# A change to a kernel

A Trainium2 kernel in Tile for eight cores. Each change is traced through the code before it is run; then its result is given, and at the end why.

## The inputs

From the reference program:

~~~python
D_MODEL = 1024
BATCH = 1
SEQ = 1024
DEPTH = 2
N_A = DEPTH // 2
N_B = DEPTH - N_A
MEM_LEN = 256
MEM_HEADS = 4
MEM_DH = D_MODEL // (2 * MEM_HEADS)
MEM_WIDTH = MEM_HEADS * MEM_DH
GLA_HEADS = 4
GLA_DV = D_MODEL // (2 * GLA_HEADS)
GLA_DK = GLA_DV // 2
GLA_QK = GLA_HEADS * GLA_DK
GLA_V = GLA_HEADS * GLA_DV
GLA_RANK = 16
GLA_TAU = 16.0
GLA_CHUNK = 64
NSA_HEADS = 8
NSA_GROUPS = 2
NSA_HPG = NSA_HEADS // NSA_GROUPS
NSA_DH = D_MODEL // (2 * NSA_HEADS)
NSA_WIDTH = NSA_HEADS * NSA_DH
KV_WIDTH = NSA_GROUPS * NSA_DH
CMP_BLOCK = 32
CMP_STRIDE = 16
CMP_HIDDEN = 256
SEL_BLOCK = 64
SEL_TOPN = 16
WINDOW = 512
Q_BLOCK = 128
FFN_DIM = ((8 * D_MODEL // 3 + 127) // 128) * 128
CONV_WIDTH = 3
EPS = 1e-6
A_PROJ = 2 * GLA_QK + 2 * GLA_V + GLA_RANK + MEM_WIDTH
B_PROJ = NSA_WIDTH + 3 * NSA_HEADS + MEM_WIDTH
SHARED_KV_PROJ = 6 * KV_WIDTH
kernel_name = 'yoco_gla_nsa_hybrid'
F32 = jnp.float32
~~~

The reference program's inputs, by name, type and shape, before any split over the cores:

~~~text
x: bfloat16 [1, 1024, 1024]
mem: bfloat16 [1, 256, 1024]
g_mix: bfloat16 [2, 1024]
g_ffn: bfloat16 [2, 1024]
g_mem: bfloat16 [2, 1024]
w_mem_kv: bfloat16 [2, 1024, 1024]
w_up: bfloat16 [2, 1024, 5632]
conv_w: bfloat16 [2, 3, 2816]
conv_b: bfloat16 [2, 2816]
w_down: bfloat16 [2, 2816, 1024]
a_w_in: bfloat16 [1, 1024, 2064]
a_w_alpha: bfloat16 [1, 16, 256]
a_b_alpha: bfloat16 [1, 256]
a_g_head: bfloat16 [1, 128]
a_w_out: bfloat16 [1, 1024, 1024]
g_kv: bfloat16 [1024]
w_kv: bfloat16 [1024, 768]
pe_k: bfloat16 [32, 64]
pe_v: bfloat16 [32, 64]
w_ck1: bfloat16 [2048, 256]
w_ck2: bfloat16 [256, 64]
w_cv1: bfloat16 [2048, 256]
w_cv2: bfloat16 [256, 64]
b_w_in: bfloat16 [1, 1024, 1048]
b_w_out: bfloat16 [1, 1024, 1024]
g_final: bfloat16 [1024]
~~~

## The kernel

This version passes the check below. Parts that the changes do not touch are left out, as marked.

~~~python
import math
import numpy as np
import ml_dtypes
import concourse.bass as bass
from concourse import mybir
# ... lines 6 to 11 stand in the diff
G8 = [list(range(8))]
NEG = -1e30
EPS = 1e-6
# ... lines 15 to 71 left out
def kernel(tc, ins, outs):
# ... lines 73 to 82 left out
    MT = [(0, 128), (128, 128), (256, 96)]
# ... lines 84 to 89 left out
    ):
        def psum(name, dt=F32, n=512):
            return pp.tile([128, n], dt, name=name, tag="ps")
        def big(name, shape, tag="u", bufs=6, dt=HF):
            return bp.tile(shape, dt, name=name, tag=tag, bufs=bufs)
        def load(dst, src, eng=None):
            return (eng or nc.sync).dma_start(out=dst, in_=src)
# ... lines 97 to 101 left out
        vecA = ctile("vecA", [36, 128])
        nc.gpsimd.memset(vecA[:], 0.0)
        grow = ctile("grow", [16, 128])
        load(grow[:], ins["g_mix"].rearrange("l (k p) -> (l k) p", p=128), nc.scalar)
        xt = [big(f"xt{H}", [128, 4, 1024], dt=BF) for H in range(2)]
        xr = ins["x"][0].rearrange("(h i p) d -> h p i d", h=2, p=128)
        for i2 in range(2):
            load(xt[0][:, 2 * i2:2 * i2 + 2, :], xr[0][:, 2 * i2:2 * i2 + 2, :])
        walpha = ctile("walpha", [16, 128])
        load(walpha[:, 0:64], ins["a_w_alpha"][0], nc.scalar)
# ... lines 112 to 117 stand in the diff
        load(wA[:, :, 256:320], awin[:, :, bass.ds(pid * 64 + 1024, 64)])
        load(wA[:, :, 0:64], awin[:, :, bass.ds(hh * 64, 64)])
        load(wA[:, :, 64:128], awin[:, :, bass.ds(hh * 64 + 256, 64)])
        small = ctile("small", [128, 16], F32)
        load(small[:], tab["small"][:])
# ... lines 123 to 129 stand in the diff
        wM = [big(f"wM{l}", [128, 8, 192], dt=BF) for l in range(2)]
        def load_wm(l):
            src = ins["w_mem_kv"][l].rearrange("(k p) c -> p k c", p=128)
# ... lines 133 to 139 left out
        load(vec[67:68, 0:64], ins["a_g_head"][:])
        wO = []
        for l, nm in ((0, "a_w_out"), (1, "b_w_out")):
# ... lines 143 to 153 left out
        for mt, (o, m) in enumerate(MT):
# ... lines 155 to 160 left out
        ones = ctile("ones", [128, 128])
# ... lines 162 to 165 left out
        halfc = cp.tile([128, 8], F32, name="halfc")
# ... lines 167 to 173 left out
        for H in range(2):
# ... lines 175 to 178 left out
        for H in range(2):
# ... lines 180 to 193 left out
        ps = psum("ps_g", BF, 1024)
# ... lines 195 to 198 left out
        def vecA_prep():
            ps = psum("ps_g2", BF, 1024)
            nc.tensor.transpose(ps[:, 0:36], vecA[:], ident[0:36, 0:36])
            nc.vector.tensor_copy(vecAf[:], ps[:, 0:36])
            nc.vector.tensor_scalar(vecAf[:, 33:34], vecAf[:, 32:33], -1.0, None, ALU.mult)
        def vec_prep():
            ps = psum("ps_g3", BF, 1024)
            nc.tensor.transpose(ps[:, 0:80], vec[:], ident[0:80, 0:80])
            nc.vector.tensor_copy(vecf[:], ps[:, 0:80])
            nc.vector.tensor_scalar(vecf[:, 70:76], vecf[:, 44:50], 0.5, None, ALU.mult)
        balf, nbalf, gheadf, gfin = vecAf[:, 32:33], vecAf[:, 33:34], vecf[0:64, 67:68], vecf[:, 68:69]
        def after(insts, ref):
            for t in insts:
                tc.add_manual_dep(t.ins, ref.ins.name, mybir.DependencyInfo(mybir.DependencyClass.Sync, mybir.DependencyReason.DATA))
        def load_ffn(l, ref=None):
# ... lines 214 to 217 left out
            wd = wp.tile([128, 3, 8, 128], BF, name=f"wd{l}", tag="wd")
            dsrc = ins["w_down"][l].rearrange("(r c) d -> c r d", r=8)
            for mt, (o, m) in enumerate(MT):
                ld.append(load(wd[0:m, mt, :, :], dsrc[o:o + m, :, :]))
            if ref is not None:
                after(ld, ref)
            return wu, wd
        def build_dg(l):
            dg = wp.tile([128, 3, 3, 128], BF, name=f"dg{l}", tag="dg")
            for mt, (o, m) in enumerate(MT):
                for j in range(3):
                    c = 26 + mt * 6 + l * 3 + j
# ... lines 230 to 238 stand in the diff
            nc.vector.tensor_tensor(hl[:, 1, :], s4[:], hl[:, 0, :], ALU.subtract)
            ps = psum("ps_sbc")
            for i in range(4):
                for e in range(2):
                    nc.tensor.matmul(ps[:, i * 128:(i + 1) * 128], lhsT=hl[:, e, i:i + 1].broadcast_to([128, 128]), rhs=ident[:], start=e == 0, stop=e == 1)
            sb = kp.tile([128, 512], F32, name="sbc", bufs=3)
            nc.scalar.copy(sb[:], ps[:])
            return sb
        memT = big("memT", [128, 8, 256])
        memn = big("memn", [128, 2, 1024])
# ... lines 249 to 255 stand in the diff
            for i in range(2):
                nc.vector.tensor_scalar(memn[:, i, :], memt[:, i, :], msc[:, i:i + 1], None, ALU.mult)
        def mem_prep():
            for i in range(2):
                ps = psum("ps_mt", HF, 1024)
                for k in range(8):
                    nc.tensor.transpose(ps[:, k * 128:(k + 1) * 128], memn[:, i, k * 128:(k + 1) * 128], identh[:])
                nc.scalar.copy(memT[:, :, i * 128:(i + 1) * 128], ps[:].rearrange("p (k t) -> p k t", k=8))
        def mem_kv(l):
            wg = wM[l][:].bitcast(HF)
            for k in range(8):
                nc.vector.tensor_scalar(wg[:, k, :], wM[l][:, k, :], vecAf[:, l * 8 + k:l * 8 + k + 1], None, ALU.mult)
            ps = psum("ps_mk")
            for k in range(8):
                nc.tensor.matmul(ps[:, 0:256], lhsT=wg[:, k, 0:128], rhs=memT[:, k, :], start=k == 0, stop=k == 7)
            mkT = cp.tile([128, 256], HF, name=f"mkT{l}")
            nc.vector.tensor_copy(mkT[:], ps[:, 0:256])
            mv = cp.tile([128, 2, 65], HF, name=f"mv{l}")
            nc.vector.memset(mv[:], 1.0)
            ps = psum("ps_mv")
            for i in range(2):
                for k in range(8):
                    nc.tensor.matmul(ps[:, i * 64:(i + 1) * 64], lhsT=memT[:, k, i * 128:(i + 1) * 128], rhs=wg[:, k, 128:192], start=k == 0, stop=k == 7)
            nc.vector.tensor_copy(mv[:, :, 0:64], ps[:, 0:128].rearrange("p (i c) -> p i c", i=2))
            return mkT, mv
        xg0, sbc0, s0 = [], [], []
# ... lines 282 to 288 stand in the diff
                    nc.vector.tensor_tensor_reduce(out=junk[:], in0=xt[H][:, i, :], in1=xt[H][:, i, :], op0=ALU.mult, op1=ALU.add, scale=1.0, scalar=0.0, accum_out=st[:, i:i + 1])
            s4 = cp.tile([128, 4], F32, name=f"s0_{H}")
            rsqrt(s4[:], st[:], 1.0 / 1024, 4)
            xg = big(f"xg0_{H}", [128, 8, 512], "xg", 3)
            for kk in range(4):
                ps = psum("ps_xT", BF, 1024)
# ... lines 295 to 298 left out
                for k2 in range(2):
                    k = kk * 2 + k2
                    if k2 == 0:
                        nc.vector.tensor_scalar(xg[:, k, :], ps[:, 0:512], gmixf[:, k:k + 1], None, ALU.mult)
                    else:
                        nc.scalar.activation(xg[:, k, :], ps[:, 512:1024], ACT.Copy, scale=gmixf[:, k:k + 1])
            s0.append(s4)
            xg0.append(xg)
        def x_prep2(H):
# ... lines 308 to 314 stand in the diff
                ps = psum("ps_ms")
                for i in range(2):
                    q = j * 2 + i
                    nc.tensor.matmul(ps[:, i * 256:(i + 1) * 256], lhsT=mqT[:, q * 128:(q + 1) * 128], rhs=mkT[:], start=True, stop=True)
                nc.vector.tensor_reduce(nm[:, 2 * j:2 * j + 2], ps[:].rearrange("p (i m) -> p i m", i=2), AX.X, ALU.max, negate=True)
            nmb = kp.tile([128, 4], BF, name="nmb_m")
            nc.vector.tensor_copy(nmb[:], nm[:])
            return nmb
        def mem_p2(mqT, mkT, nmb):
# ... lines 324 to 332 stand in the diff
                nc.tensor.matmul(ps[:], lhsT=ones[0:1, :], rhs=nmr[:], start=False, stop=True)
                nc.scalar.activation(pt[:, i, :], ps[:], ACT.Exp, scale=128 ** -0.5)
            return pt
        def mem_p3(pt, mv):
            ps = psum("ps_mo")
            pv = ps[:, 0:260].rearrange("p (q d) -> p q d", q=4)
            for q in range(4):
                for i in range(2):
                    nc.tensor.matmul(pv[:, q, :], lhsT=pt[:, i, q * 128:(q + 1) * 128], rhs=mv[:, i, :], start=i == 0, stop=i == 1)
            rc = kp.tile([128, 4, 1], F32, name="rc_m")
            nc.vector.reciprocal(rc[:], pv[:, :, 64:65])
            ob = kp.tile([128, 4, 64], HF, name="ob_m")
            nc.vector.tensor_tensor(ob[:], pv[:, :, 0:64], rc[:].broadcast_to([128, 4, 64]), ALU.mult)
            return ob
        def mem_t(ob, ps):
            for q in range(4):
                nc.tensor.matmul(ps[64:128, q * 128:(q + 1) * 128], lhsT=ob[:, q, :], rhs=identh[:], start=True, stop=True)
        def gather(dst, src, stream):
            with tc.collective(replica_groups=G8, shared_outs=[dst], sems=1, stream=stream) as cc:
                (recv,) = cc.sems
                inc = cc.remote_dma_broadcast_einops(dst, src, remote_sem=recv, repeat="R p f -> S p R f")
                cc.wait_inc(recv, inc, acquire=[dst])
        class Sent:
# ... lines 356 to 398 stand in the diff
        def gla(H):
            xg, s4 = xg0[H], s0[H]
# ... lines 401 to 429 stand in the diff
            Fk = kp.tile([64, 8, 1], F32, name="Fk")
            nc.scalar.activation(Fk[:], lm[:], ACT.Exp, scale=1.0 / 16)
            Mq = kp.tile([64, 8, 1], F32, name="Mq")
            nc.scalar.activation(Mq[:], b3[0:64, :, 31:32], ACT.Exp, scale=1.0 / 16)
# ... lines 434 to 443 stand in the diff
            nc.vector.tensor_tensor(qi[:].rearrange("p (c t) -> p c t", t=64), qt[:].rearrange("p (c t) -> p c t", t=64), Mq[:].broadcast_to([64, 8, 64]), ALU.mult)
            yield
            ps_v = psum("ps_v")
# ... lines 447 to 453 stand in the diff
            nc.vector.tensor_tensor(vt[:, :, 64:128], pv4[:, :, bass.ds(voth, 1), :].rearrange("p i o e -> p i (o e)"), sb4, ALU.mult)
# ... lines 455 to 468 stand in the diff
                nc.tensor.transpose(ps_kt[:, i * 64:(i + 1) * 64], kh[:, i * 128:(i + 1) * 128], ident[0:64, 0:64])
            kht = kp.tile([128, 4, 64], BF, name="kht")
            nc.scalar.copy(kht[:], ps_kt[:, 0:256].rearrange("p (i d) -> p i d", i=4))
            ps_a = psum("ps_a")
            for i in range(4):
                nc.tensor.matmul(ps_a[:, i * 128:(i + 1) * 128], lhsT=kt[:, i * 128:(i + 1) * 128], rhs=qt[:, i * 128:(i + 1) * 128], start=True, stop=True)
            nc.vector.copy_predicated(attb[H][:], gmask[:], ps_a[:])
            kvs = [psum(f"ps_kv{j}") for j in range(2)]
            for i in range(4):
                for j in range(2):
                    nc.tensor.matmul(kvs[j][0:64, i * 128:(i + 1) * 128], lhsT=kht[64 * j:64 * j + 64, i, :], rhs=vt[64 * j:64 * j + 64, i, :], start=True, stop=True)
            Sb = kp.tile([64, 8, 128], HF, name="Sb", bufs=1)
            if H == 1:
                nc.scalar.copy(Sb[:, 0, :], Sst[:, 8, :])
            for c in range(8):
                src = 8 if (H == 1 and c == 0) else c
                i, j = c // 2, c % 2
                nc.vector.scalar_tensor_tensor(Sst[:, c + 1, :], Sst[:, src, :], Dc[:, c, :], kvs[j][0:64, i * 128:(i + 1) * 128], ALU.mult, ALU.add)
            if H == 0:
                nc.scalar.copy(Sb[:, 0:4, :], Sst[:, 0:4, :])
            else:
# ... lines 490 to 495 stand in the diff
                nc.tensor.matmul(ps_o[:, i * 128:(i + 1) * 128], lhsT=vt[:, i, :], rhs=attb[H][:, i * 128:(i + 1) * 128], start=True, stop=False)
# ... lines 497 to 516 stand in the diff
            gather(omg[:], om[:], f"o{H}")
            omgs[0, H] = omg
        xcur = []
        def x_own():
            for H in range(2):
                ps = psum("ps_xo", BF, 1024)
                for i in range(4):
                    nc.tensor.transpose(ps[:, i * 128:(i + 1) * 128], xo[:, H * 4 + i, :], ident[:])
# ... lines 525 to 541 stand in the diff
        refs = {}
        ugs = {}
        def ffn_up(l, H, h, W):
            wu, wd, dg = W
            def evac_a(mt):
                o, m = MT[mt]
                a = kp.tile([128, 514], HF, name="a_s")
                if H == 0:
# ... lines 550 to 564 stand in the diff
                o, m = MT[mt]
                a, bs = a_s[mt], b_s[mt]
# ... lines 567 to 573 stand in the diff
                u = u2[H] if mt == 2 else kp.tile([128, 512], HF, name="u_s", bufs=3)
                refs["u", l, H, mt] = nc.vector.scalar_tensor_tensor(u[0:m, :], psc[0:m, :], vecf[0:m, 44 + cc:45 + cc], bs[0:m, :], ALU.add, ALU.mult)
                g = big(f"ug{l}{H}{mt}", [128, 8, 512])
                gather(g[:], u[:], f"u{H}{mt}")
                ugs[l, H, mt] = g
            pa, pb, a_s, b_s = {}, {}, {}, {}
            for mt, (o, m) in enumerate(MT):
                pa[mt] = psum("ps_ua")
                proj(pa[mt], wu, o, m, h.xg)
# ... lines 583 to 585 left out
                yield
                pb[mt] = psum("ps_ub")
                proj(pb[mt], wu, 352 + o, m, h.xg)
                if mt == 0:
                    scales(h)
                    evac_a(0)
                evac_b(mt)
# ... lines 593 to 602 stand in the diff
            wkv = ins["w_kv"].rearrange("(k p) c -> p k c", p=128)
            masks = ctile("masks", [128, 4, 128], BF, "t3")
            load(masks[:], tab["masks"][:])
            cmask = ctile("cmask", [128, 8, 64], BF, "t4")
            load(cmask[:], tab["cmask"][:])
            cmaskT = ctile("cmaskT", [64, 1024], BF, "t1")
# ... lines 609 to 613 left out
            wc1 = cp.tile([128, 32, 64], BF, name="wc1", tag="t2")
            load(wc1[0:64], ins["w_ck1"].rearrange("(j d) c -> d j c", d=64))
            load(wc1[64:128], ins["w_cv1"].rearrange("(j d) c -> d j c", d=64))
            wc2 = cp.tile([128, 4, 64], BF, name="wc2")
            load(wc2[0:64], ins["w_ck2"].rearrange("(r p) d -> p r d", p=64))
            load(wc2[64:128], ins["w_cv2"].rearrange("(r p) d -> p r d", p=64))
            pe = kp.tile([32, 128], BF, name="pe", bufs=1)
            load(pe[:, 0:64], ins["pe_k"][:])
            load(pe[:, 64:128], ins["pe_v"][:])
            for pos, idx in ((0, 2), (64, 4), (128, 0), (192, 1), (256, 3), (320, 5)):
                load(wB[:, :, pos:pos + 64], wkv[:, :, bass.ds(grp * 64 + idx * 128, 64)])
            bwin = ins["b_w_in"][0].rearrange("(k p) c -> p k c", p=128)
            load(wB[:, :, 384:387], bwin[:, :, bass.ds(pid * 3 + 512, 3)])
            load(wB[:, :, 392:456], bwin[:, :, bass.ds(pid * 64, 64)])
# ... lines 628 to 645 stand in the diff
                ps = psum("ps_peb")
                for j in range(32):
                    nc.tensor.matmul(ps[r0:r0 + 64, 0:1], lhsT=wc1[r0:r0 + 64, j, :], rhs=peT[r0:r0 + 64, j:j + 1], start=j == 0, stop=j == 31)
                nc.vector.tensor_copy(pebias[r0:r0 + 64, :], ps[r0:r0 + 64, 0:1])
            L1["pebias"] = pebias
            L1["kcvc"] = cp.tile([128, 1024], HF, name="kcvc", tag="t0")
        def nsa(H, h):
            wB, wc1, wc2, masks, cmask, cmaskT, pebias = (L1[k] for k in ("wBh", "wc1", "wc2", "masks", "cmask", "cmaskT", "pebias"))
            kcvc = L1["kcvc"]
            xg = h.xg
            cs = slice(H * 512, H * 512 + 512)
            om = kp.tile([128, 512], HF, name="om")
# ... lines 658 to 662 left out
            sbc, s4 = h.sbc, h.s4
# ... lines 664 to 671 left out
            n0, nn = (0, 31) if H == 0 else (31, 32)
# ... lines 673 to 682 left out
            g1 = kp.tile([128, 32], F32, name="g1")
# ... lines 684 to 690 left out
            gather(hg[:], hs[:], f"h{H}")
            gl = kp.tile([128, 4, 3], F32, name="gl")
            for i2 in range(2):
                ps = psum("ps_vv")
                pv = ps[:, 0:264].rearrange("p (i c) -> p i c", i=2)
                for i in range(2):
                    tt = i2 * 2 + i
                    for k in range(8):
                        nc.tensor.matmul(pv[:, i, 0:131], lhsT=xg[:, k, tt * 128:(tt + 1) * 128], rhs=wB[:, k, 256:387], start=k == 0, stop=k == 7)
                kt0 = H * 4 + i2 * 2
                sc = s4[:, i2 * 2:i2 * 2 + 2].unsqueeze(2)
                for br in range(2):
                    nc.vector.tensor_tensor(Vp[:, kt0:kt0 + 2, br, 0:64], pv[:, :, br * 64:br * 64 + 64], sc.broadcast_to([128, 2, 64]), ALU.mult)
# ... lines 704 to 714 stand in the diff
            for qq in range(4):
                qi = H * 4 + qq
                ql = qp[0:68, qi * 128:(qi + 1) * 128]
                for seg in range(qi // 4 + 1):
                    k0, k1 = seg * 4, min(qi + 1, seg * 4 + 4)
                    n = (k1 - k0) * 128
                    ps = psum("ps_s1")
                    diag = k1 == qi + 1
# ... lines 723 to 725 left out
                    nc.vector.tensor_reduce(mx[:, 0, qq, seg:seg + 1], ps[:, 0:n], AX.X, ALU.max)
                lo = max(0, qi - 4)
                segs = [(lo, qi + 1)] if qi < 4 else [(lo, qi), (qi, qi + 1)]
                for si, (k0, k1) in enumerate(segs):
                    n = (k1 - k0) * 128
                    ps = psum("ps_w1")
                    diag = k1 == qi + 1
                    low = qi >= 4 and k0 == lo
                    nc.tensor.matmul(ps[:, 0:n], lhsT=ql, rhs=kp_w[0:68, k0 * 128:k1 * 128], start=True, stop=not (diag or low))
                    if diag:
                        nc.tensor.matmul(ps[:, n - 128:n], lhsT=ident[:], rhs=masks[:, 0, :], start=False, stop=True)
                    if low:
# ... lines 738 to 743 stand in the diff
            ps = psum("ps_kc2")
            for r in range(4):
                nc.tensor.matmul(ps[0:64, 0:32], lhsT=wc2[0:64, r, :], rhs=hsel[0:64, r, :], start=r == 0, stop=r == 3)
            nc.vector.tensor_copy(kp_c[0:64, c0:c0 + 32], ps[0:64, 0:32])
# ... lines 748 to 750 left out
            nc.vector.tensor_copy(vcp[c0:c0 + 32, 0:64], ps[0:32, 0:64])
            nk = 32 * (H + 1)
            ps = psum("ps_c1")
            for qq in range(4):
                qi = H * 4 + qq
                nc.tensor.matmul(ps[:, qq * nk:(qq + 1) * nk], lhsT=qp[0:68, qi * 128:(qi + 1) * 128], rhs=kp_c[0:68, 0:nk], start=True, stop=False)
                nc.tensor.matmul(ps[:, qq * nk:(qq + 1) * nk], lhsT=ident[:], rhs=cmask[:, qi, 0:nk], start=False, stop=True)
            nc.vector.tensor_reduce(mx[:, 2, :, 0], ps[:, 0:4 * nk].rearrange("p (q n) -> p q n", q=4), AX.X, ALU.max)
            nm = kp.tile([128, 4, 3], F32, name="nm")
            nc.vector.tensor_reduce(nm[:].rearrange("p q b -> p b q"), mx[:], AX.X, ALU.max, negate=True)
            nc.vector.tensor_tensor(nm[:, :, 2], nm[:, :, 2], small[:, 2 + H * 4:6 + H * 4], ALU.mult)
            nmb = kp.tile([128, 4, 3], BF, name="nmb")
            nc.vector.tensor_copy(nmb[:], nm[:])
            pt_m = mem_p2(mqT, mk[1][0], nmb_m)
            ps = psum("ps_nm")
            for qq in range(4):
                nc.tensor.matmul(ps[0:3, qq * 128:(qq + 1) * 128], lhsT=nmb[:, qq, :], rhs=ident[:], start=True, stop=True)
            nc.scalar.copy(qp[96:99, cs], ps[0:3, :])
            ob_m = mem_p3(pt_m, mk[1][1])
# ... lines 770 to 776 stand in the diff
                ps = psum("ps_s2")
                diag = kt >= 4 * H
                nc.tensor.matmul(ps[:, 0:n], lhsT=kp_s[0:99, kt * 128:(kt + 1) * 128], rhs=qp[0:99, q0 * 128:q0 * 128 + n], start=True, stop=not diag)
                if diag:
                    nc.tensor.matmul(ps[:, 0:128], lhsT=ident[:], rhs=masks[:, 1, :], start=False, stop=True)
                nc.scalar.activation(pts[:, kt, 512 - n:512], ps[:, 0:n], ACT.Exp)
                q1 = min(kt + 5, 4 * H + 4)
                n = (q1 - q0) * 128
                low = kt + 4 < 4 * H + 4
                ps = psum("ps_w2")
                nc.tensor.matmul(ps[:, 0:n], lhsT=kp_w[0:99, kt * 128:(kt + 1) * 128], rhs=qp[0:99, q0 * 128:q0 * 128 + n], start=True, stop=not (diag or low))
# ... lines 788 to 801 left out
            for q2 in range(2):
                ps = psum("ps_pv")
                pv = ps[:, 0:390].rearrange("p (q b d) -> p q b d", q=2, b=3)
                for q1_ in range(2):
                    qq = q2 * 2 + q1_
                    qi = H * 4 + qq
# ... lines 808 to 813 left out
                    nc.tensor.matmul(pv[:, q1_, 0, :], lhsT=ptc[0:nk, qc], rhs=vcp[0:nk, :], start=True, stop=True)
# ... lines 815 to 818 left out
                ob = kp.tile([128, 2, 3, 64], HF, name="ob")
                nc.vector.tensor_tensor(ob[:], pv[:, :, :, 0:64], wg[:].unsqueeze(3).broadcast_to([128, 2, 3, 64]), ALU.mult)
                for q1_ in range(2):
                    qq = q2 * 2 + q1_
                    for b in range(3):
                        nc.tensor.matmul(pst[0:64, qq * 128:(qq + 1) * 128], lhsT=ob[:, q1_, b, :], rhs=identh[:], start=b == 0, stop=b == 2)
            nc.vector.tensor_copy(om[:], pst[:])
# ... lines 826 to 874 stand in the diff
        run(g1)
# ... lines 876 to 920 stand in the diff
        run(n1, 2)
        run(up0, 2)
        f1 = out_proj(1, 1)
        run(up0)
        send_stat(f1)
# ... lines 926 to 933 stand in the diff
~~~

## The check

Each version is built for the chip and then run in the instruction-level simulator with its race detector on. The run must end, and the outputs must be finite and agree with the reference within bounds. A version can fail by a data race, a semaphore race, a deadlock, NaN or inf, wrong values, a read of memory that it has not written, or a refusal by the build. The simulator fills memory that was never written with NaN and refuses most reads of bytes that still belong to an earlier tile. Tile gives a tile its slot at its first write; tiles of one tag take their slots in the order in which the code first writes them, while other ready work may be reordered; a deadlock over slots is found when the kernel is built.

## Change 1, to the kernel above

~~~diff
--- before.py
+++ after.py
@@ -6,6 +6,7 @@
 BF = mybir.dt.bfloat16
 HF = mybir.dt.float16
 F32 = mybir.dt.float32
+I32 = mybir.dt.int32
 ACT = mybir.ActivationFunctionType
 ALU = mybir.AluOpType
 AX = mybir.AxisListType
@@ -112,6 +113,7 @@
         load(walpha[:, 64:128], ins["a_w_alpha"][0], nc.scalar)
         load(vecA[32:33, 0:64], ins["a_b_alpha"][:], nc.scalar)
         load(vecA[32:33, 64:128], ins["a_b_alpha"][:], nc.scalar)
+        load(vecA[0:16, :], ins["g_mem"].rearrange("l (k p) -> (l k) p", p=128), nc.scalar)
         wA = wp.tile([128, 8, 464], BF, name="wA")
         awin = ins["a_w_in"][0].rearrange("(k p) c -> p k c", p=128)
         load(wA[:, :, 320:336], awin[:, :, 1536:1552])
@@ -123,7 +125,6 @@
         load(wA[:, :, 128:256], awin[:, :, bass.ds(hh * 128 + 512, 128)])
         for i2 in range(2):
             load(xt[1][:, 2 * i2:2 * i2 + 2, :], xr[1][:, 2 * i2:2 * i2 + 2, :])
-        load(vecA[0:16, :], ins["g_mem"].rearrange("l (k p) -> (l k) p", p=128))
         memt = big("memt", [128, 2, 1024], dt=BF)
         load(memt[:], ins["mem"][0].rearrange("(i p) d -> p i d", p=128))
         load(wA[:, :, 336:464], awin[:, :, bass.ds(hh * 128 + 1552, 128)])
@@ -230,9 +231,16 @@
                     nc.vector.tensor_scalar(dg[0:m, mt, j, 0:m], ident[0:m, 0:m], vecf[0:m, c:c + 1], None, ALU.mult)
             return dg
         def rsqrt(dst, ms, scale, n):
-            tmp = kp.tile([128, 8], F32, name="rst")
-            nc.vector.tensor_scalar(tmp[:, 0:n], ms, scale, EPS, ALU.mult, ALU.add)
-            nc.gpsimd.tensor_tensor(dst, tmp[:, 0:n], halfc[:, 0:n], ALU.pow)
+            r = kp.tile([128, 4, 8], F32, name="rst")
+            v, hv, y, t = (r[:, i, 0:n] for i in range(4))
+            nc.vector.tensor_scalar(v, ms, scale, EPS, ALU.mult, ALU.add)
+            nc.vector.tensor_scalar(hv, v, -0.5, None, ALU.mult)
+            nc.vector.tensor_scalar(t.bitcast(I32), v.bitcast(I32), 1, None, ALU.logical_shift_right)
+            nc.vector.tensor_scalar(y.bitcast(I32), t.bitcast(I32), -1.0, 1597463007.0, ALU.mult, ALU.add)
+            for it in range(3):
+                nc.vector.tensor_tensor(t, y, y, ALU.mult)
+                nc.vector.tensor_tensor(t, t, hv, ALU.mult)
+                nc.vector.scalar_tensor_tensor(dst if it == 2 else y, t, 1.5, y, ALU.add, ALU.mult)
         def sbc_from(s4):
             hl = kp.tile([128, 2, 4], BF, name="s_hl")
             nc.vector.tensor_copy(hl[:, 0, :], s4[:])
@@ -249,7 +257,7 @@
         def mem_stat():
             mss = kp.tile([128, 2], F32, name="mss")
             for i in range(2):
-                junk = kp.tile([128, 1024], BF, name="junk", tag="f", bufs=9)
+                junk = kp.tile([128, 1024], BF, name="junk", tag="f", bufs=8)
                 nc.scalar.activation(junk[:], memt[:, i, :], ACT.Square, accum_out=mss[:, i:i + 1])
             msc = cp.tile([128, 2], F32, name="msc")
             rsqrt(msc[:], mss[:], 1.0 / 1024, 2)
@@ -282,7 +290,7 @@
         def x_prep(H):
             st = kp.tile([128, 4], F32, name="st0")
             for i in range(4):
-                junk = kp.tile([128, 1024], BF, name="junk2", tag="f", bufs=9)
+                junk = kp.tile([128, 1024], BF, name="junk2", tag="f", bufs=8)
                 if i % 2 == 0:
                     nc.scalar.activation(junk[:], xt[H][:, i, :], ACT.Square, accum_out=st[:, i:i + 1])
                 else:
@@ -308,7 +316,7 @@
             sbc0.append(sbc_from(s0[H]))
         def proj(ps, W, c0, m, xg):
             for k in range(8):
-                nc.tensor.matmul(ps[0:m, :], lhsT=W[:, k, c0:c0 + m], rhs=xg[:, k, :], start=k == 0, stop=k == 7)
+                nc.tensor.matmul(ps[0:m, :], lhsT=W[:, k, c0:c0 + m], rhs=xg[:, k, 0:512], start=k == 0, stop=k == 7)
         def mem_p1(mqT, mkT):
             nm = kp.tile([128, 4], F32, name="nm_m")
             for j in range(2):
@@ -324,9 +332,9 @@
             psr = psum("ps_mr")
             for q in range(4):
                 nc.tensor.matmul(psr[0:1, q * 128:(q + 1) * 128], lhsT=nmb[:, q:q + 1], rhs=ident[:], start=True, stop=True)
-            nmr = kp.tile([1, 512], BF, name="nmr_m", tag="h", bufs=20)
+            nmr = kp.tile([1, 512], BF, name="nmr_m", tag="h", bufs=19)
             nc.scalar.copy(nmr[:], psr[0:1, :])
-            pt = kp.tile([128, 2, 512], HF, name="pt_m", tag="f", bufs=9)
+            pt = kp.tile([128, 2, 512], HF, name="pt_m", tag="f", bufs=8)
             for i in range(2):
                 ps = psum("ps_mst")
                 nc.tensor.matmul(ps[:], lhsT=mkT[:, i * 128:(i + 1) * 128], rhs=mqT[:], start=True, stop=False)
@@ -356,43 +364,36 @@
             pass
         def send_x(ps, gcol, nm, H):
             h = Sent()
-            h.H = H
-            xb = kp.tile([128, 512], HF, name="xb", tag="h", bufs=20)
-            if gcol is None:
-                nc.vector.tensor_tensor(xb[:], ps[:], xcur[H][:], ALU.add)
-            else:
-                nc.vector.scalar_tensor_tensor(xb[:], ps[:], gcol, xsc[H][:], ALU.mult, ALU.add)
-            h.xb = xb
-            if nm is not None:
-                h.xg = big(f"xg_{nm}{H}", [128, 8, 512], "xg", 3)
-                gather(h.xg[:], xb[:], f"x{H}")
             t = kp.tile([128, 512], F32, name=f"xc_{nm}{H}", tag="xc", bufs=4)
             nc.vector.tensor_tensor(t[:], ps[:], xcur[H][:], ALU.add)
             xcur[H] = t
-            h.sq = kp.tile([128, 512], BF, name="sq", tag="h", bufs=20)
+            h.sq = kp.tile([128, 512], BF, name="sq", tag="h", bufs=19)
             nc.scalar.activation(h.sq[:], t[:], ACT.Square)
+            h.xb = kp.tile([128, 520], HF, name="xb", bufs=3)
+            if gcol is None:
+                nc.vector.tensor_copy(h.xb[:, 0:512], t[:])
+            else:
+                nc.vector.tensor_scalar(h.xb[:, 0:512], t[:], gcol, None, ALU.mult)
+            h.H, h.nm = H, nm
             return h
-        def prescale(H, gcol):
-            t = kp.tile([128, 512], F32, name=f"xs{H}", tag="f", bufs=9)
-            nc.vector.tensor_scalar(t[:], xcur[H][:], gcol, None, ALU.mult)
-            xsc[H] = t
-        xsc = {}
+        def put_stat(h, dst, n):
+            ps = psum("ps_st")
+            for i in range(n // 128):
+                nc.tensor.matmul(ps[:, i:i + 1], lhsT=h.sq[:, i * 128:(i + 1) * 128], rhs=ones[:, 0:1], start=True, stop=True)
+            nc.vector.tensor_copy(dst.bitcast(F32), ps[:, 0:n // 128])
         def send_stat(h):
-            ps = psum("ps_st")
-            for i in range(4):
-                nc.tensor.matmul(ps[:, i:i + 1], lhsT=h.sq[:, i * 128:(i + 1) * 128], rhs=ones[:, 0:1], start=True, stop=True)
-            st = kp.tile([128, 4], F32, name="stx")
-            nc.vector.tensor_copy(st[:], ps[:, 0:4])
-            h.sg = kp.tile([128, 8, 4], F32, name="stg")
-            gather(h.sg[:], st[:], f"s{h.H}")
-        def recv_stat(sg):
+            put_stat(h, h.xb[:, 512:520], 512)
+            h.xg = big(f"xg_{h.nm}{h.H}", [128, 8, 520], "xg", 3)
+            gather(h.xg[:], h.xb[:], f"x{h.H}")
+        def recv_stat(fg, n):
+            k = n // 128
             ms = kp.tile([128, 4], F32, name="msx")
-            nc.vector.tensor_reduce(ms[:], sg[:].rearrange("p r i -> p i r"), AX.X, ALU.add)
+            nc.vector.tensor_reduce(ms[:, 0:k], fg[:, :, n:n + 2 * k].bitcast(F32).rearrange("p r i -> p i r"), AX.X, ALU.add)
             s4 = kp.tile([128, 4], F32, name="s4x", bufs=4)
-            rsqrt(s4[:], ms[:], 1.0 / 1024, 4)
+            rsqrt(s4[:, 0:k], ms[:, 0:k], 1.0 / 1024, k)
             return s4
         def scales(h):
-            h.s4 = recv_stat(h.sg)
+            h.s4 = recv_stat(h.xg, 512)
             h.sbc = sbc_from(h.s4)
         omgs = {}
         mk = {}
@@ -401,29 +402,32 @@
             om = kp.tile([128, 512], HF, name="om")
             ps_r = psum("ps_r")
             proj(ps_r, wA, 256, 80, xg)
-            x_prep2(H)
-            sbc = sbc0[H]
-            alr = kp.tile([16, 512], HF, name="alr", tag="h", bufs=20)
-            nc.vector.tensor_tensor(alr[:], ps_r[64:80, :], sbc[64:80, :], ALU.mult)
-            rT = kp.tile([64, 512], HF, name="rT", tag="h", bufs=20)
-            nc.vector.tensor_tensor(rT[:], ps_r[0:64, :], sbc[0:64, :], ALU.mult)
             ps_qk = psum("ps_qk")
             proj(ps_qk, wA, 0, 128, xg)
+            x_prep2(H)
+            if H == 0:
+                vecA_prep()
+            sbc = sbc0[H]
+            alr = kp.tile([16, 512], HF, name="alr", tag="h", bufs=19)
+            nc.vector.tensor_tensor(alr[:], ps_r[64:80, :], sbc[64:80, :], ALU.mult)
+            rT = kp.tile([64, 512], HF, name="rT", tag="h", bufs=19)
+            nc.vector.tensor_tensor(rT[:], ps_r[0:64, :], sbc[0:64, :], ALU.mult)
+            yield
             ps_z = psum("ps_z")
             nc.tensor.matmul(ps_z[:], lhsT=walpha[:], rhs=alr[:], start=True, stop=True)
-            ab = kp.tile([128, 512], F32, name="ab", tag="f", bufs=9)
+            ab = kp.tile([128, 512], F32, name="ab", tag="f", bufs=8)
             nc.scalar.activation(ab[:], ps_z[:], ACT.Abs, bias=balf)
             nc.scalar.activation(ab[:], ab[:], ACT.Exp, scale=-1.0)
             nc.scalar.activation(ab[:], ab[:], ACT.Ln, bias=bln[:, 0:1])
-            mn = kp.tile([128, 512], F32, name="mn", tag="f", bufs=9)
+            mn = kp.tile([128, 512], F32, name="mn", tag="f", bufs=8)
             nc.scalar.activation(mn[:], ps_z[:], ACT.Relu, scale=-1.0, bias=nbalf)
             nc.vector.tensor_tensor(mn[:], mn[:], ab[:], ALU.add)
-            b = kp.tile([128, 512], F32, name="bcs", tag="f", bufs=9)
+            b = kp.tile([128, 512], F32, name="bcs", tag="f", bufs=8)
             nc.vector.tensor_tensor_scan(b[:], scanm[:], mn[:], 0.0, ALU.mult, ALU.subtract)
             b3 = b[:].rearrange("p (c t) -> p c t", t=64)
-            bm = kp.tile([128, 512], F32, name="bm", tag="f", bufs=9)
+            bm = kp.tile([128, 512], F32, name="bm", tag="f", bufs=8)
             nc.vector.tensor_tensor(bm[:].rearrange("p (c t) -> p c t", t=64), b3, b3[:, :, 31:32].broadcast_to([128, 8, 64]), ALU.subtract)
-            E = kp.tile([128, 512], F32, name="E", tag="f", bufs=9)
+            E = kp.tile([128, 512], F32, name="E", tag="f", bufs=8)
             nc.scalar.activation(E[:], bm[:], ACT.Exp, scale=small[:, 0:1], bias=small[:, 1:2])
             lm = kp.tile([64, 8, 1], F32, name="lm")
             nc.vector.tensor_tensor(lm[:], b3[0:64, :, 63:64], b3[0:64, :, 31:32], ALU.subtract)
@@ -434,10 +438,10 @@
             Dc = kp.tile([64, 8, 1], F32, name="Dc")
             nc.scalar.activation(Dc[:], b3[0:64, :, 63:64], ACT.Exp, scale=1.0 / 16)
             nc.vector.tensor_tensor(E[:], E[:], sbc[:], ALU.mult)
-            qt = kp.tile([64, 512], BF, name="qt", tag="h", bufs=20)
-            kt = kp.tile([64, 512], BF, name="kt", tag="h", bufs=20)
-            kh = kp.tile([64, 512], BF, name="kh", tag="h", bufs=20)
-            qi = kp.tile([64, 512], BF, name="qi", tag="h", bufs=20)
+            qt = kp.tile([64, 512], BF, name="qt", tag="h", bufs=19)
+            kt = kp.tile([64, 512], BF, name="kt", tag="h", bufs=19)
+            kh = kp.tile([64, 512], BF, name="kh", tag="h", bufs=19)
+            qi = kp.tile([64, 512], BF, name="qi", tag="h", bufs=19)
             nc.vector.tensor_tensor(kt[:], ps_qk[64:128, :], E[64:128, :], ALU.mult)
             nc.vector.tensor_tensor(kh[:].rearrange("p (c t) -> p c t", t=64), kt[:].rearrange("p (c t) -> p c t", t=64), Fk[:].broadcast_to([64, 8, 64]), ALU.mult)
             nc.vector.tensor_tensor(qt[:], ps_qk[0:64, :], E[0:64, :], ALU.mult)
@@ -447,7 +451,7 @@
             for i in range(4):
                 for k in range(8):
                     nc.tensor.matmul(ps_v[:, i * 128:(i + 1) * 128], lhsT=xg[:, k, i * 128:(i + 1) * 128], rhs=wA[:, k, 128:256], start=k == 0, stop=k == 7)
-            vt = kp.tile([128, 4, 128], HF, name="vt", tag="h", bufs=20)
+            vt = kp.tile([128, 4, 128], HF, name="vt", tag="h", bufs=19)
             pv4 = ps_v[:].rearrange("p (i s e) -> p i s e", i=4, s=2)
             sb4 = s4[:].unsqueeze(2).broadcast_to([128, 4, 64])
             nc.vector.tensor_tensor(vt[:, :, 0:64], pv4[:, :, bass.ds(vown, 1), :].rearrange("p i o e -> p i (o e)"), sb4, ALU.mult)
@@ -455,14 +459,12 @@
             yield
             ps_q = psum("ps_mq")
             proj(ps_q, wA, 336, 128, xg)
-            mqT = kp.tile([128, 512], HF, name="mqT", tag="h", bufs=20)
+            mqT = kp.tile([128, 512], HF, name="mqT", tag="h", bufs=19)
             nc.vector.tensor_tensor(mqT[:], ps_q[:], sbc[:], ALU.mult)
-            sg = kp.tile([64, 512], F32, name="sgr", tag="f", bufs=9)
+            sg = kp.tile([64, 512], F32, name="sgr", tag="f", bufs=8)
             nc.vector.tensor_scalar(sg[:], rT[:], -80.0, None, ALU.max)
             nc.scalar.activation(sg[:], sg[:], ACT.Exp, scale=-1.0)
             nc.scalar.activation(sg[:], sg[:], ACT.Ln, bias=bln[0:64, 0:1])
-            yield
-            nmb = mem_p1(mqT, mk[0][0])
             yield
             ps_kt = psum("ps_kt", BF, 1024)
             for i in range(4):
@@ -490,6 +492,8 @@
                 nc.scalar.copy(Sb[:, 1:4, :], Sst[:, 1:4, :])
             nc.scalar.copy(Sb[:, 4:8, :], Sst[:, 4:8, :])
             yield
+            nmb = mem_p1(mqT, mk[0][0])
+            yield
             pt = mem_p2(mqT, mk[0][0], nmb)
             ps_o = psum("ps_o")
             for i in range(4):
@@ -497,20 +501,20 @@
                 for j in range(2):
                     c = 2 * i + j
                     nc.tensor.matmul(ps_o[:, c * 64:(c + 1) * 64], lhsT=Sb[:, c, :], rhs=qi[:, c * 64:(c + 1) * 64], start=False, stop=j == 1)
-            osq = kp.tile([128, 512], BF, name="osq", tag="h", bufs=20)
+            osq = kp.tile([128, 512], BF, name="osq", tag="h", bufs=19)
             nc.scalar.activation(osq[:], ps_o[:], ACT.Square)
             yield
             ob = mem_p3(pt, mk[0][1])
             ps_n = psum("ps_n")
             nc.tensor.matmul(ps_n[0:64, :], lhsT=ones[:, 0:64], rhs=osq[:], start=True, stop=True)
-            rs = kp.tile([64, 512], F32, name="rs", tag="f", bufs=9)
+            rs = kp.tile([64, 512], F32, name="rs", tag="f", bufs=8)
             nc.scalar.activation(rs[:], ps_n[0:64, :], ACT.Ln, scale=1.0 / 128, bias=bln[0:64, 1:2])
             nc.vector.scalar_tensor_tensor(rs[:], rs[:], 0.5, sg[:], ALU.mult, ALU.add)
             nc.scalar.activation(rs[:], rs[:], ACT.Exp, scale=-1.0)
             ps_m = psum("ps_mT")
             mem_t(ob, ps_m)
             nc.scalar.copy(om[64:128, :], ps_m[64:128, :])
-            og = kp.tile([64, 512], F32, name="og", tag="f", bufs=9)
+            og = kp.tile([64, 512], F32, name="og", tag="f", bufs=8)
             nc.vector.scalar_tensor_tensor(og[:], ps_o[0:64, :], gheadf, rT[:], ALU.mult, ALU.mult)
             nc.vector.tensor_tensor(om[0:64, :], og[:], rs[:], ALU.mult)
             omg = big(f"omg0_{H}", [128, 8, 512], "u", 6)
@@ -525,17 +529,16 @@
                 t = kp.tile([128, 512], F32, name=f"xc{H}", tag="xc", bufs=4)
                 nc.scalar.copy(t[:], ps[:, 0:512])
                 xcur.append(t)
-        def add_proj(terms, nm, mid=None):
+        def add_proj(terms, nm, mid=None, nc_=512):
             ps = psum("ps_" + nm)
             n = len(terms)
             for i, (w, r) in enumerate(terms):
                 if mid is not None and i == n // 2:
                     mid()
-                nc.tensor.matmul(ps[:], lhsT=w, rhs=r, start=i == 0, stop=i == n - 1)
+                nc.tensor.matmul(ps[:, 0:nc_], lhsT=w, rhs=r, start=i == 0, stop=i == n - 1)
             return ps
         def out_proj(l, H):
             g = vecf[:, 24 + l:25 + l]
-            prescale(H, g)
             ps = add_proj([(wO[l][:, k, :], omgs[l, H][:, k, :]) for k in range(8)], f"op{l}")
             return send_x(ps, g, f"f{l}", H)
         halo = {}
@@ -550,15 +553,16 @@
                     nc.vector.memset(a[:, 0:2], 0.0)
                 else:
                     nc.vector.tensor_copy(a[0:m, 0:2], halo[l, mt][0:m, :])
-                nc.vector.tensor_tensor(a[0:m, 2:514], pa[mt][0:m, :], h.sbc[0:m, :], ALU.mult)
+                ev = nc.vector.tensor_tensor(a[0:m, 2:514], pa[mt][0:m, :], h.sbc[0:m, :], ALU.mult)
                 if H == 0:
                     hl = kp.tile([128, 2], HF, name=f"halo{mt}", tag=f"halo{mt}")
                     nc.vector.tensor_copy(hl[0:m, :], a[0:m, 512:514])
                     halo[l, mt] = hl
                 a_s[mt] = a
+                refs["a", l, H, mt] = ev
             def evac_b(mt):
                 o, m = MT[mt]
-                bs = kp.tile([128, 512], HF, name="b_s", tag="h", bufs=20)
+                bs = kp.tile([128, 512], HF, name="b_s", tag="h", bufs=19)
                 nc.vector.scalar_tensor_tensor(bs[0:m, :], pb[mt][0:m, :], 0.5, h.sbc[0:m, :], ALU.mult, ALU.mult)
                 b_s[mt] = bs
             def conv(mt):
@@ -567,7 +571,7 @@
                 psc = psum("ps_uc")
                 for j in range(3):
                     nc.tensor.matmul(psc[0:m, :], lhsT=dg[0:m, mt, j, 0:m], rhs=a[0:m, j:j + 512], start=j == 0, stop=j == 2)
-                th = kp.tile([128, 512], HF, name="th", tag="h", bufs=20)
+                th = kp.tile([128, 512], HF, name="th", tag="h", bufs=19)
                 cc = mt * 2 + l
                 nc.scalar.activation(th[0:m, :], psc[0:m, :], ACT.Tanh, scale=0.5, bias=vecf[0:m, 70 + cc:71 + cc])
                 nc.vector.scalar_tensor_tensor(bs[0:m, :], th[0:m, :], 1.0, bs[0:m, :], ALU.add, ALU.mult)
@@ -593,10 +597,10 @@
                 if mt == 2:
                     conv(2)
                 yield
-        def down(l, H, W, mid=None):
+        def down(l, H, W, mid=None, c0=0, n=512):
             wd = W[1]
-            terms = [(wd[0:m, mt, r, :], ugs[l, H, mt][0:m, r, :]) for mt, (o, m) in enumerate(MT) for r in range(8)]
-            return add_proj(terms, f"dn{l}", mid)
+            terms = [(wd[0:m, mt, r, :], ugs[l, H, mt][0:m, r, c0:c0 + n]) for mt, (o, m) in enumerate(MT) for r in range(8)]
+            return add_proj(terms, f"dn{l}", mid, n)
         L1 = {}
         def l1_loads():
             wB = wp.tile([128, 8, 584], BF, name="wB")
@@ -628,18 +632,19 @@
             load(wB[:, :, 456:584], bwin[:, :, bass.ds(hh * 128 + 536, 128)])
             load_wo(1, "b_w_out")
             L1.update(wB=wB, masks=masks, cmask=cmask, cmaskT=cmaskT, wc1=wc1, wc2=wc2, pe=pe)
-        def l1_prep():
-            wB, wc1 = L1["wB"], L1["wc1"]
-            wBh = wB[:].bitcast(HF)
-            for k in range(8):
+        def fold(k, ref):
+            wB = L1["wB"]
+            L1["wBh"] = wBh = wB[:].bitcast(HF)
+            with tc.issue_after(ref.ins):
                 nc.vector.tensor_scalar(wBh[:, k, 0:384], wB[:, k, 0:384], vecf[:, 16 + k:17 + k], None, ALU.mult)
                 nc.vector.tensor_scalar(wBh[:, k, 384:387], wB[:, k, 384:387], gmixf[:, 8 + k:9 + k], None, ALU.mult)
                 nc.vector.tensor_scalar(wBh[:, k, 392:584], wB[:, k, 392:584], gmixf[:, 8 + k:9 + k], None, ALU.mult)
-            L1["wBh"] = wBh
+        def l1_prep():
+            wc1 = L1["wc1"]
             ps = psum("ps_pe", BF, 1024)
             nc.tensor.transpose(ps[:, 0:32], L1["pe"][:], ident[0:32, 0:32])
             peT = cp.tile([128, 32], BF, name="peT")
-            nc.vector.tensor_copy(peT[:], ps[:, 0:32])
+            nc.scalar.copy(peT[:], ps[:, 0:32])
             pebias = cp.tile([128, 1], F32, name="pebias")
             for b in range(2):
                 r0 = 64 * b
@@ -704,11 +709,11 @@
                 nc.vector.tensor_tensor(gl[:, i2 * 2:i2 * 2 + 2, :], pv[:, :, 128:131], sc.broadcast_to([128, 2, 3]), ALU.mult)
             nc.scalar.activation(gl[:], gl[:], ACT.Tanh, scale=0.5)
             nc.vector.tensor_scalar(gl[:], gl[:], 1.0, 0.5, ALU.add, ALU.mult)
+            yield
             ps = psum("ps_mq1")
             proj(ps, wB, 456, 128, xg)
-            mqT = kp.tile([128, 512], HF, name="mqT", tag="h", bufs=20)
+            mqT = kp.tile([128, 512], HF, name="mqT", tag="h", bufs=19)
             nc.vector.tensor_tensor(mqT[:], ps[:], sbc[:], ALU.mult)
-            nmb_m = mem_p1(mqT, mk[1][0])
             yield
             mx = kp.tile([128, 3, 4, 2], F32, name="mx")
             nc.vector.memset(mx[:], -3.0e38)
@@ -738,6 +743,8 @@
                         nc.tensor.matmul(ps[:, 0:128], lhsT=ident[:], rhs=masks[:, 2, :], start=False, stop=True)
                     nc.vector.tensor_reduce(mx[:, 1, qq, si:si + 1], ps[:, 0:n], AX.X, ALU.max)
                 yield
+            nmb_m = mem_p1(mqT, mk[1][0])
+            yield
             c0 = 32 * H
             hsel = kp.tile([128, 4, 32], HF, name="hsel")
             nc.vector.tensor_scalar(hsel[:], hg[:, bass.ds(vgrp * 4, 4), :], 0.5, None, ALU.mult)
@@ -770,7 +777,7 @@
             yield
             pts = big(f"pts{H}", [128, 8, 512])
             ptw = big(f"ptw{H}", [128, 8, 512])
-            ptc = kp.tile([64, 512], HF, name="ptc", tag="h", bufs=20)
+            ptc = kp.tile([64, 512], HF, name="ptc", tag="h", bufs=19)
             for kt in range(4 * H + 4):
                 q0 = max(kt, 4 * H)
                 n = (4 * H + 4 - q0) * 128
@@ -826,49 +833,59 @@
             omg = big(f"omg1_{H}", [128, 8, 512], "u", 6)
             gather(omg[:], om[:], f"o{H}")
             omgs[1, H] = omg
-        def final1(H, ps):
-            h = send_x(ps, gfin, None, H)
+        class Fin:
+            pass
+        def fin_mm(H, c0, n, mid=None):
+            h = Fin()
+            h.H, h.c0, h.n = H, c0, n
+            ps = down(1, H, W1, mid, c0, n)
+            t = kp.tile([128, 512], F32, name="xfin", tag="f", bufs=8)
+            nc.vector.tensor_tensor(t[:, 0:n], ps[:, 0:n], xcur[H][:, c0:c0 + n], ALU.add)
+            h.xb = kp.tile([128, 512], HF, name="xbf", tag="h", bufs=19)
+            nc.vector.tensor_scalar(h.xb[:, 0:n], t[:, 0:n], gfin, None, ALU.mult)
+            h.sq = kp.tile([128, 512], BF, name="sqf", tag="h", bufs=19)
+            nc.scalar.activation(h.sq[:, 0:n], t[:, 0:n], ACT.Square)
             return h
-        def final2(h):
-            H = h.H
+        def fin_out(h):
+            H, c0, n = h.H, h.c0, h.n
+            k = n // 128
+            ob = kp.tile([128, 520], HF, name="xb", bufs=3)
             ps = psum("ps_fin", HF, 1024)
-            for i in range(4):
+            for i in range(k):
                 nc.tensor.transpose(ps[:, i * 128:(i + 1) * 128], h.xb[:, i * 128:(i + 1) * 128], identh[:])
-            ob = kp.tile([128, 512], HF, name="ofin", tag="h", bufs=20)
-            nc.vector.tensor_copy(ob[:], ps[:, 0:512])
-            fg = big(f"fg{H}", [128, 8, 512], "u", 6)
-            gather(fg[:], ob[:], f"x{H}")
-            send_stat(h)
-            s4 = recv_stat(h.sg)
-            fo = big(f"fo{H}", [128, 4, 1024], "xg", 3, BF)
-            dst = out[0, H * 512:(H + 1) * 512, :].rearrange("(i p) d -> p i d", p=128)
-            for i in range(4):
+            nc.vector.tensor_copy(ob[:, 0:n], ps[:, 0:n])
+            put_stat(h, ob[:, n:n + 2 * k], n)
+            fg = big(f"fg{H}{c0}", [128, 8, n + 2 * k], "u", 6)
+            gather(fg[:], ob[:, 0:n + 2 * k], f"fin{H}{c0}")
+            s4 = recv_stat(fg, n)
+            fo = big(f"fo{H}{c0}", [128, k, 1024], "xg", 3, BF)
+            dst = out[0, H * 512 + c0:H * 512 + c0 + n, :].rearrange("(i p) d -> p i d", p=128)
+            for i in range(k):
                 o_ = fo[:, i, :].rearrange("p (r f) -> p r f", r=8)
-                i_ = fg[:, :, i * 128:(i + 1) * 128]
-                if i % 2 == 0:
-                    nc.vector.tensor_scalar(o_, i_, s4[:, i:i + 1], None, ALU.mult)
-                else:
-                    nc.scalar.activation(o_, i_, ACT.Copy, scale=s4[:, i:i + 1])
-                nc.sync.dma_start(out=dst[:, i], in_=fo[:, i, :])
+                nc.vector.tensor_scalar(o_, fg[:, :, i * 128:(i + 1) * 128], s4[:, i:i + 1], None, ALU.mult)
+                (nc.sync if i % 2 == 0 else nc.scalar).dma_start(out=dst[:, i], in_=fo[:, i, :])
         def run(g, n=1):
             for _ in range(n):
                 next(g, None)
         x_prep(0)
-        vecA_prep()
         g0 = gla(0)
-        run(g0)
+        run(g0, 2)
         x_prep(1)
         run(g0, 2)
         mem_stat()
         g1 = gla(1)
+        run(g1, 2)
+        mem_prep()
+        run(g0)
+        mk[0] = mem_kv(0)
+        run(g0)
+        vec_prep()
+        run(g0)
         run(g1)
-        mem_prep()
-        mk[0] = mem_kv(0)
-        run(g0, 2)
-        vec_prep()
-        run(g0, 2)
-        run(g1, 3)
+        run(g0)
+        run(g1)
         x_own()
+        run(g1)
         f0 = out_proj(0, 0)
         W0 = load_ffn(0)
         l1_loads()
@@ -876,45 +893,55 @@
         send_stat(f0)
         run(g1)
         W0 = W0 + (build_dg(0),)
+        mk[1] = mem_kv(1)
         run(g1)
-        mk[1] = mem_kv(1)
         up0 = ffn_up(0, 0, f0, W0)
         run(up0, 2)
+        fold(0, refs["a", 0, 0, 0])
         f1 = out_proj(0, 1)
         run(up0)
         send_stat(f1)
-        run(up0, 3)
+        fold(1, refs["a", 0, 0, 1])
+        run(up0)
+        fold(2, refs["a", 0, 0, 1])
+        l1_prep()
+        run(up0)
+        fold(3, refs["a", 0, 0, 2])
+        run(up0)
+        fold(4, refs["a", 0, 0, 2])
         up1 = ffn_up(0, 1, f1, W0)
         run(up1, 2)
-        with tc.issue_after(refs["u", 0, 0, 2].ins):
-            l1_prep()
-        run(up1, 2)
+        fold(5, refs["a", 0, 1, 0])
+        fold(6, refs["a", 0, 1, 0])
+        run(up1)
+        fold(7, refs["a", 0, 1, 1])
         h0 = send_x(down(0, 0, W0), None, "l1", 0)
         run(up1)
         send_stat(h0)
-        run(up1)
+        run(up1, 2)
         n0 = nsa(0, h0)
         run(n0, 2)
         h1 = send_x(down(0, 1, W0), None, "l1", 1)
         W1 = load_ffn(1, refs["kc", 0])
+        run(n0)
+        send_stat(h1)
         with tc.issue_after(refs["kc", 0].ins):
             W1 = W1 + (build_dg(1),)
-        run(n0)
-        send_stat(h1)
-        run(n0, 3)
-        run(n0)
+        run(n0, 4)
+        run(n0, 2)
         n1 = nsa(1, h1)
         run(n1)
-        run(n0, 4)
+        run(n0, 2)
+        run(n1)
+        run(n0, 3)
         run(n1)
         run(n1)
-        run(n0, 2)
-        run(n1, 3)
+        run(n0)
+        run(n1, 4)
+        f0 = out_proj(1, 0)
         run(n1)
-        f0 = out_proj(1, 0)
-        run(n1, 2)
         send_stat(f0)
-        run(n1, 2)
+        run(n1, 4)
         up0 = ffn_up(1, 0, f0, W1)
         run(n1, 4)
         run(up0)
@@ -926,8 +953,7 @@
         run(up0, 2)
         up1 = ffn_up(1, 1, f1, W1)
         run(up1, 6)
-        prescale(0, gfin)
-        prescale(1, gfin)
-        e0 = final1(0, down(1, 0, W1))
-        e1 = final1(1, down(1, 1, W1, lambda: final2(e0)))
-        final2(e1)
+        e0 = fin_mm(0, 0, 512)
+        e1 = fin_mm(1, 0, 256, lambda: fin_out(e0))
+        e2 = fin_mm(1, 256, 256, lambda: fin_out(e1))
+        fin_out(e2)
~~~

### Trace

1. Hunks in order.
 - `I32` is added.
 - The `g_mem` load into `vecA[0:16]` moves earlier, onto the scalar queue.
 - `rsqrt` becomes a bit-trick seed plus three Newton steps on VectorE; tile `rst` grows to [128,4,8].
 - Tag "f" goes 9→8 and tag "h" 20→19.
 - `proj` reads `xg[:, k, 0:512]`.
 - `send_x` / `send_stat` merge the sum of squares into a 520-wide `xb` and `xg`; the `s{H}` gathers and `prescale` go.
 - `gla` and `nsa` move their yields and `mem_p1`.
 - `add_proj` / `down` take a column range.
 - `fold` splits `l1_prep`.
 - The tail becomes `fin_mm` / `fin_out` over 512, 256 and 256 columns, and the driver is re-interleaved.

2. `vecA`: the memset precedes the loads in the code, and the new load still precedes `vecA_prep()`. That call now sits in `gla(0)` segment 1. `balf` is first read in segment 2 (`ab`), and `mem_kv` reads `vecAf` later. Write comes before read in both.

3. `rsqrt` arithmetic. Does the integer form survive an fp32 ALU? The shift has integer input and output; the Trainium skill's DVE page says logical shifts are exact on raw bits. Then `t * -1 + 1597463007` is computed in fp32: values near 5e8 to 1.6e9 round by up to about 64, a relative seed error near 1e-5 in the mantissa. The seed's own error is about 3 percent. Newton: `hv = -0.5v`, `t = y*y*hv`, `(t + 1.5)*y` is the right step, and three of them reach fp32 noise. `dst` gets the third. `n` is 2 or 4, within 8.

4. Packed statistics. `xb` is [128,520] HF; `put_stat` writes `h.xb[:, 512:520].bitcast(F32)`, byte 1024, 4 floats, aligned. `send_x` writes 0:512, so all 520 columns are written before `gather(h.xg[:], h.xb[:], ...)`. On receipt, `fg[:, :, 512:520].bitcast(F32)` has row step 520 halves = 260 floats, so [128,8,4] reduces over ranks into `ms[:, 0:4]`. For n = 256: k = 2, width 260, step 130 floats, offset 512 bytes, `ms[:, 0:2]`, and only `s4[:, 0:2]` is computed and read. `sbc_from` reads all of `s4` only on the n = 512 path. Could float halves seen as fp16 be taken for NaN? The gather copies bytes, and arithmetic reads those columns only through F32; `proj` stops at 512. No printed arithmetic reads them as fp16, though whether the simulator inspects a copy's payload is not shown.

5. `h.xg` now exists only after `send_stat`. Is every reader after it? Layer 0: `send_stat(f0)` before `up0`; `send_stat(f1)` before `up1`; `send_stat(h0)` before `n0`; `send_stat(h1)` before `n1`. Layer 1: `send_stat(f0)` before `up0`, `send_stat(f1)` before `up1`. All hold. Algebra: `(ps + xcur)*gcol` equals the old `ps*gcol + xcur*gcol`.

6. `gla` segments: 1 rT, 2 qi, 3 vt, 4 sg, 5 Sb, 6 `mem_p1`, 7 osq, 8 gather. g0 runs 1,2, then 3,4; g1 runs 1,2; `mem_prep`; g0 5; `mk[0]`; g0 6. So `mk[0]` exists at its first read. `vec_prep` precedes g0 segment 8, which reads `gheadf`. g1 segment 5 reads `Sst[:, 8]` after g0 segment 5. g1 gets 2+1+1+1, then the kept `run(g1)`, then two more: 8, ending before `out_proj(0, 1)`. `x_own` precedes `out_proj(0, 0)`.

7. `fold` references. `fold(0)` needs `refs["a",0,0,0]`: set in `up0` segment 2, after `run(up0, 2)`. Later `evac_a(1)` and `evac_a(2)` must be in left-out lines 583-585, since no printed line of the loop calls them and `conv(mt)` needs `a_s[mt]`. Then segment 3 sets a1 and segment 5 a2. `fold(1)`, `fold(2)` follow segment 3, `fold(3)` segment 5, `fold(4)` segment 6, `fold(5)`, `fold(6)` follow `up1` segment 2, `fold(7)` segment 3. All eight k are done before `nsa(0)` is created, and `L1["wBh"]` is set. The ordering edges point to earlier VectorE work, so no cycle comes from them.

8. `nsa` yields: one added after `gl`, one after `nmb_m`. Old n0 runs: 2+1+3+1+4+2 = 13; new: 2+1+4+2+2+3+1 = 15, matching plus two. So `omgs[1,0]` exists before `out_proj(1, 0)`. n1: old 17, new 1+1+1+1+4+1+4+4+2 = 19 before `out_proj(1, 1)`. n0 ends after n1's fourth segment, before n1's compressed scores read `kp_c[0:68, 0:64]`. `nmb_m` is written before `mem_p2`.

9. Slots. "h": g0 holds at most 8 and g1 6 by then, plus `nmr` and `osq`: 16 of 19. "f": five short-lived tiles per `gla`, then `sg`, `pt`, `rs`, `og`; two interleaved stay within 8. "xb" with 3: at most two sends are open, each freed by its own gather. "xg" with 3: f01 needs xg0_0, dead after g0; l10 needs xg0_1; later ones likewise. "u": at the tail three `ug` of H = 1 and up to three `fg`, six in all. PSUM: `ps_o`, `ps_qk` and, in `ffn_up`, the first `ps_ua` are held across yields alone, with few others open. No allocation is seen waiting on a later one.

10. Space. `xg` +384, `u` +768 (`fg00` is 8320 bytes), `xb` +3120, "h" −1024, "f" −2048: about +1200 bytes, less the dropped `stx` and `stg`, plus `rst` growth of 96 per buffer. The pool total cannot be formed from the printed lines; growth is small.

11. Tail. `down(1, H, W1, mid, c0, n)` slices `c0:c0 + n`; `add_proj` writes `ps[:, 0:n]`, and `t` reads that range. `fin_out(e0)` runs inside e1's accumulation but into its own bank tiles, so that group's `has_written` bits are untouched; the skill's PSUM page ties the clearing to one bank. Columns 0:512, 256 and 256 cover all 1024 rows. `gfin` is per feature before the transpose, `s4` per token after it. Correct. Streams: 14 before, 15 after; a limit is not shown.

12. Weighing. No fault follows from the printed lines. The riskiest new access is the F32 view of columns 512:520 in the gathered tile; `put_stat(h, h.xb[:, 512:520], 512)` ahead of the gather closes it. What remains open is the space total and a possible builder refusal of the integer forms. The forecast is that the version will pass.

Verdict before the run: it passes the check (chance of passing: 73 in 100).

### Result

The version produced NaN or inf.

~~~text
concourse.bass_interp.WorkerFailure: Worker process crashed during simulation: 1 (exit code 1), 2 (exit code 1), 3 (exit code 1), 4 (exit code 1), 5 (exit code 1), 6 (exit code 1), 7 (exit code 1), 8 (exit code 1)
Worker 1 raised bass_rust.NonfiniteError: xb_848 has 13 nan elements, 0.01953125%
(The other workers' errors are in this exception's `raised`, and on stderr.)
~~~

## Trying a fix

The message counts 13 NaN elements in `xb_848`, 0.01953125 percent: 13 / 0.0001953125 = 66560 = 128 x 520, the full `xb` tile in float16. Change 1 made `put_stat` write `dst.bitcast(F32)` into columns 512:520. `gather(h.xg[:], h.xb[:], ...)` then presents those columns as float16. Of 512 float32 sums, a low half has an all-ones float16 exponent about once in 32, so about 16 elements; 13 fits. Step 4 raised this doubt but dismissed it. The repair sends real float16 numbers in the same eight columns. `put_stat` therefore writes the sum over 128 as a float16 value plus its float16 remainder, and `recv_stat` adds both parts with scale 1/8. One mend also covers `fin_out`, which shares both helpers.

~~~diff
--- before.py
+++ after.py
@@ -381,5 +381,7 @@
             for i in range(n // 128):
                 nc.tensor.matmul(ps[:, i:i + 1], lhsT=h.sq[:, i * 128:(i + 1) * 128], rhs=ones[:, 0:1], start=True, stop=True)
-            nc.vector.tensor_copy(dst.bitcast(F32), ps[:, 0:n // 128])
+            k = n // 128
+            nc.vector.tensor_scalar(dst[:, 0:k], ps[:, 0:k], 1.0 / 128, None, ALU.mult)
+            nc.vector.scalar_tensor_tensor(dst[:, k:2 * k], ps[:, 0:k], 1.0 / 128, dst[:, 0:k], ALU.mult, ALU.subtract)
         def send_stat(h):
             put_stat(h, h.xb[:, 512:520], 512)
@@ -388,8 +390,9 @@
         def recv_stat(fg, n):
             k = n // 128
-            ms = kp.tile([128, 4], F32, name="msx")
-            nc.vector.tensor_reduce(ms[:, 0:k], fg[:, :, n:n + 2 * k].bitcast(F32).rearrange("p r i -> p i r"), AX.X, ALU.add)
+            ms = kp.tile([128, 8], F32, name="msx")
+            nc.vector.tensor_reduce(ms[:, 0:2 * k], fg[:, :, n:n + 2 * k].rearrange("p r i -> p i r"), AX.X, ALU.add)
+            nc.vector.tensor_tensor(ms[:, 0:k], ms[:, 0:k], ms[:, k:2 * k], ALU.add)
             s4 = kp.tile([128, 4], F32, name="s4x", bufs=4)
-            rsqrt(s4[:, 0:k], ms[:, 0:k], 1.0 / 1024, k)
+            rsqrt(s4[:, 0:k], ms[:, 0:k], 1.0 / 8, k)
             return s4
         def scales(h):
~~~

Every column of the gathered tile is now a finite float16, provided that the mean square per core stays below 65504. Value plus remainder keeps about 22 bits, and the factors 1/128 and 1/8 give 1/1024. `msx` grows by 16 bytes per buffer before padding, and no gather or slot is added. The build had already passed. The first run stopped on an `xb` tile, so a race or wrong values later could still be hidden. A pass is likely. Chance of passing: 80 in 100.

The patched version passed the check.

The run bears out the cause: with float16 numbers in the eight columns, the non-finite report is gone and no second fault shows; nothing was run on a chip. The patch removes the NaN patterns that the check reports and keeps the merged gather; it serves the checker and mends nothing that a chip would meet. It gives up exact F32 sums and adds a VectorE instruction in `put_stat` and one in `recv_stat`. "dismissed it" is too strong: step 4 says "is not shown", and step 12 drops the doubt.

## Why change 1 failed

The deciding rule shows in the message's count of 2-byte elements and in the passing run: the simulator judges finiteness by the element type under which bytes are read, a gather's source included. The message names the tile and not the instruction; that it is the gather's read is inferred, because the gather is the printed access that takes all 520 columns as float16. Before the change, `stx` and `stg`, both F32 tiles with their own gather, kept the sums out of any float16 tile.

On a chip the broadcast copies bytes and arithmetic reads those columns only as F32, so only the checker objects.

The trace in hindsight. Step 4 reached the place and asked the right question. It then rested on "arithmetic reads those columns only through F32". That shows the values are right, but not that the check stays silent. It left "whether the simulator inspects a copy's payload" open, and step 12 dropped this from its list of what remained. Step 12 also said the write `put_stat(h, h.xb[:, 512:520], 512)` closes the risk, though that very write puts the bad patterns there.

The printed code showed the danger: the gather takes `h.xb[:]` whole, and the check lists "NaN or inf" among its failures. Counting 512/32 would have made such a pattern near certain. Only the simulator's treatment of a copy's payload was not printed, and that should have stayed open in the weighing.

A smaller slip in step 7: `fold(2)` follows `up0` segment 4, not 3.

To carry over. When a change packs fp32 words into a 16-bit float tile through a bitcast, check every read that covers those words, whole tile or slice and copies included, under the dtype of that access: about 1 in 32 arbitrary low halves has fp16's NaN or inf exponent, and this simulator reports it.
